# A change to a kernel

A Trainium2 kernel in Tile for eight cores. Each change is traced through the code before it is run; then its result is given, and at the end why.

## The inputs

From the reference program:

~~~python
D_MODEL = 1024
BATCH = 1
SEQ = 256
DEPTH = 2
N_A = DEPTH // 2
N_B = DEPTH - N_A
CONV_W = 3
N_HEADS = 16
HEAD_DIM = D_MODEL // N_HEADS
ATT_DIM = N_HEADS * HEAD_DIM
MOBA_BLOCK = 256
MOBA_TOP_K = 3
Q_CHUNK = 128
N_BUCKETS = 32
MAX_EXACT = N_BUCKETS // 2
REL_MAX_DIST = 128
D_FF = 2816
FFN_CONV_W = 3
EPS = 1e-6
NEG = -1e30
kernel_name = "yoco_shortconv_moba_convglu"
_drawn_inputs = setup_float32
def setup_float32(seed: int = 0) -> dict:
    key = jax.random.key(0)
    ks = jax.random.split(key, 20)
    f32 = jnp.float32
    nrm = lambda k, shape, sc: (jax.random.normal(k, shape, f32) * sc)
    gain = lambda k, shape: 1.0 + 0.05 * jax.random.normal(k, shape, f32)
    return {
        "x": jax.random.normal(ks[0], (BATCH, SEQ, D_MODEL), f32),
        "a_norm": gain(ks[1], (N_A, D_MODEL)),
        "a_w_in": nrm(ks[2], (N_A, D_MODEL, 3 * D_MODEL), D_MODEL ** -0.5),
        "a_conv": nrm(ks[3], (N_A, CONV_W, D_MODEL), CONV_W ** -0.5),
        "a_w_out": nrm(ks[4], (N_A, D_MODEL, D_MODEL), D_MODEL ** -0.5),
        "kv_norm": gain(ks[5], (D_MODEL,)),
        "w_k": nrm(ks[6], (D_MODEL, ATT_DIM), D_MODEL ** -0.5),
        "w_v": nrm(ks[7], (D_MODEL, ATT_DIM), D_MODEL ** -0.5),
        "b_norm": gain(ks[8], (N_B, D_MODEL)),
        "b_w_q": nrm(ks[9], (N_B, D_MODEL, ATT_DIM), D_MODEL ** -0.5),
        "b_w_o": nrm(ks[10], (N_B, ATT_DIM, D_MODEL), ATT_DIM ** -0.5),
        "rel_bias": nrm(ks[11], (N_BUCKETS, N_HEADS), 0.5),
        "f_norm": gain(ks[12], (DEPTH, D_MODEL)),
        "f_w_up": nrm(ks[13], (DEPTH, D_MODEL, 2 * D_FF), D_MODEL ** -0.5),
        "f_conv": nrm(ks[14], (DEPTH, FFN_CONV_W, 2 * D_FF), FFN_CONV_W ** -0.5),
        "f_conv_b": nrm(ks[15], (DEPTH, 2 * D_FF), 0.02),
        "f_w_down": nrm(ks[16], (DEPTH, D_FF, D_MODEL), D_FF ** -0.5),
        "final_norm": gain(ks[17], (D_MODEL,)),
    }
def setup_float32(seed=0):
    import zlib
    import numpy as np
    out = dict(_drawn_inputs(seed))
    spreads = {}
    factors = {'kv_norm': 5.23, 'b_norm': 8.0, 'f_conv_b': 3.465}
    for name, (base, spread) in spreads.items():
        noise = np.random.default_rng([zlib.crc32(name.encode()), seed]).standard_normal(out[name].shape)
        drawn = base * np.exp(spread * noise) if base else spread * noise
        out[name] = __import__('jax').numpy.asarray(drawn.astype(out[name].dtype))
    for name, factor in factors.items():
        out[name] = (out[name] * factor).astype(out[name].dtype)
    return out
def setup_inputs():
    return {k: jnp.asarray(v).astype(jnp.bfloat16) for k, v in setup_float32(0).items()}
~~~

## The kernel

This version passes the check below. Lines that stand in the diff are not repeated here, as marked.

~~~python
import math
import numpy as np
import ml_dtypes
import concourse.bass as bass
from concourse import masks, mybir
ACT = mybir.ActivationFunctionType
OP = mybir.AluOpType
AX = mybir.AxisListType
F32 = mybir.dt.float32
F16 = mybir.dt.float16
BF16 = mybir.dt.bfloat16
D = 1024
T = 256
NC = 8
FS = 352
DFF = 2816
MT = [128, 128, 96]
NEG = -1e30
def input_shard_spec():
    A = ("core_a", "core_b", "hbm")
    return {
        "a_conv": (None, None, A),
        "a_w_out": (None, None, A),
        "w_k": (None, A),
        "w_v": (None, A),
        "b_w_q": (None, None, A),
        "b_w_o": (None, None, A),
        "rel_bias": (None, A),
        "f_w_down": (None, A, None),
    }
def bucket_onehot():
    m = np.arange(384)
    d = 255 - m
    n = np.maximum(d, 0)
    nf = np.maximum(n, 1).astype(np.float32)
    large = 16 + (np.log(nf / np.float32(16)) / np.float32(math.log(8.0)) * 16).astype(np.int32)
    b = np.where(n < 16, n, np.minimum(large, 31))
    e = np.zeros((33, 384), np.float32)
    e[b[d >= 0], m[d >= 0]] = 1.0
    e[32, m[d < 0]] = 1.0
    return e.astype(ml_dtypes.bfloat16)
def kernel(tc, ins, outs):
    nc = tc.nc
    with tc.sbuf_pool(name="sb", bufs=1) as sb, \
         tc.sbuf_pool(name="wk", bufs=3) as wk, \
         tc.tile_pool(name="dr", bufs=1, space=bass.MemoryType.DRAM) as dr, \
         tc.psum_pool(name="pmm", bufs=4) as pmm, \
         tc.psum_pool(name="pcv", bufs=2) as pcv, \
         tc.psum_pool(name="pst", bufs=1) as pst, \
         tc.psum_pool(name="ptp", bufs=1) as ptp, \
         tc.manual_schedule():
        emit(tc, nc, ins, outs[0], sb, wk, dr, pmm, pcv, pst, ptp)
def emit(tc, nc, ins, out, sb, wk, dr, pmm, pcv, pst, ptp):
    V, S, G, PE, SP = nc.vector, nc.scalar, nc.gpsimd, nc.tensor, nc.sync
    H = 128
    SYNC = mybir.DependencyInfo(mybir.DependencyClass.Sync, mybir.DependencyReason.DATA)
    onehot = nc.inline_tensor(bucket_onehot(), name="bucket_onehot")
    def two(n, shape, dt=F16):
        return [sb.tile(shape, dt, name=f"{n}{x}") for x in "ab"]
    def ag(n):
# ... lines 61 to 70 stand in the diff
    p1_s, p1_r = two("p1s", [128, NC, H]), two("p1r", [128, NC, H])
    f_m, f_a = ag("f")
    idb = sb.tile([128, 128], BF16, name="idb")
    masks.make_identity(nc, idb[:])
    wz = sb.tile([128, 512], BF16, name="wz")
    V.memset(wz[:], 0.0)
    nra = sb.tile([8, 128], BF16, name="nra")
    xt = sb.tile([128, 2, D], BF16, name="xt")
    cm = sb.tile([3, 128], BF16, name="cm")
    for t, q in ((0, SP), (1, S)):
        q.dma_start(out=xt[:, t], in_=ins["x"][0, t * 128:(t + 1) * 128, :])
    S.dma_start(out=nra[:], in_=ins["a_norm"][0].rearrange("(c p) -> c p", p=128))
    G.dma_start(out=cm[:], in_=ins["a_conv"][0])
    onec = sb.tile([128, 1], BF16, name="onec")
    V.memset(onec[:], 1.0 / D)
    for X in range(2):
        V.memset(st4[X][:, NC], 1e-6)
    mhalf = sb.tile([128, 1], F32, name="mhalf")
    V.memset(mhalf[:], -0.5)
    dum = sb.tile([128, 1], F32, name="dum")
    V.memset(dum[:], 0.0)
    def table(fn):
        S.activation(dum[:], dum[:], fn)
    table(ACT.Silu)
    def warm(ps, n, cols=128):
        for _ in range(n):
            PE.matmul(ps[:, 0:cols], wz[:, 0:128], wz[:, 0:cols], start=True, stop=True)
    def load(dst, src, gate=None):
        d = SP.dma_start(out=dst, in_=src)
        if gate is not None:
            tc.add_manual_dep(d.ins, gate.ins.name, SYNC, reason="pace")
        return d
    pid = SP.partition_id()
    win = sb.tile([128, 3, 8, 128], BF16, name="win")
    wi = ins["a_w_in"][0].rearrange("(c p) n -> p c n", p=128)
    for j in (1, 2, 0):
        load(win[:, j], wi[:, :, bass.ds(pid * 128 + j * 1024, 128)])
    cw = sb.tile([8, 6, 128], BF16, name="cw")
    V.memset(cw[:], 0.0)
    cwf = cw[:].rearrange("r a b -> r (a b)")
    cols = lambda w: w.rearrange("(c p) n -> p c n", p=128)
    wout = sb.tile([128, 8, 128], BF16, name="wout")
    wq = sb.tile([128, 8, 128], BF16, name="wq")
    wkk = sb.tile([128, 8, 128], BF16, name="wkk")
    wv = sb.tile([128, 8, 128], BF16, name="wv")
    wo = sb.tile([128, 8, 128], BF16, name="wo")
    up = [sb.tile([128, 2, 8, FS], BF16, name=f"up{l}") for l in range(2)]
    dn = [sb.tile([128, 3, D], BF16, name=f"dn{l}") for l in range(2)]
    def load_up(l, h, q, gate=None):
        wu = cols(ins["f_w_up"][l])
        load(up[l][:, h, 4 * q:4 * q + 4], wu[:, 4 * q:4 * q + 4, bass.ds(pid * FS + h * DFF, FS)], gate)
    def load_dn(l, gate=None):
        load(dn[l][:, 0:2], ins["f_w_down"][l, 0:256].rearrange("(c p) n -> p c n", p=128), gate)
        load(dn[l][0:96, 2], ins["f_w_down"][l, 256:352], gate)
    load(wout[:], cols(ins["a_w_out"][0]))
    xo = sb.tile([128, 2, 128], BF16, name="xo")
    for h in range(2):
        load(cwf[0:6, h * 384:h * 384 + FS],
             ins["f_conv"][:].rearrange("l j n -> (l j) n")[:, bass.ds(pid * FS + h * DFF, FS)])
        load(cwf[6:8, h * 384:h * 384 + FS], ins["f_conv_b"][:, bass.ds(pid * FS + h * DFF, FS)])
    load_up(0, 0, 0)
    nrb = sb.tile([40, 128], BF16, name="nrb")
    G.dma_start(out=nrb[0:16], in_=ins["f_norm"][:].rearrange("l (c p) -> (l c) p", p=128))
    G.dma_start(out=nrb[16:24], in_=ins["kv_norm"][:].rearrange("(c p) -> c p", p=128))
    G.dma_start(out=nrb[24:32], in_=ins["b_norm"][0].rearrange("(c p) -> c p", p=128))
    G.dma_start(out=nrb[32:40], in_=ins["final_norm"][:].rearrange("(c p) -> c p", p=128))
    rbx = sb.tile([33, 2], BF16, name="rbx")
    oh = sb.tile([33, 384], BF16, name="oh")
    V.memset(rbx[:], NEG)
    G.dma_start(out=rbx[0:32], in_=ins["rel_bias"][:, :])
    G.dma_start(out=oh[:], in_=onehot[:, :])
    idh = sb.tile([128, 128], F16, name="idh")
    V.tensor_copy(idh[:], idb[:])
    idf = sb.tile([128, 128], F32, name="idf")
    V.tensor_copy(idf[:], idb[:])
    pidv = V.partition_id()
    def power(me, name, n=128):
        rt = sb.tile([n, 1], F32, name=name + "t")
        G.tensor_tensor(rt[:], me, mhalf[0:n], op=OP.pow)
        return rt
    def bcast(rt, X=0):
        pb = (ptp if X else pst).tile([128, H], F32, name="pbc", tag="tp" if X else "st")
        PE.matmul(pb[:], rt[:].to_broadcast([128, 128]), idf[:], start=True, stop=True)
        return pb
# ... lines 155 to 169 stand in the diff
    def px_t(t):
        for q in range(2):
            px = (pcv if t == 0 else pmm).tile([128, 4, H], BF16, name="px", tag="mm" if t else "cv")
            for c in range(4):
                PE.transpose(px[:, c], xt[:, t, (q * 4 + c) * 128:(q * 4 + c + 1) * 128], idb[:])
            pxs[(t, q)] = px
    px_t(0)
    pg = ptp.tile([128, 8], BF16, name="pg", tag="tp")
    PE.transpose(pg[:], nra[:], idb[0:8, 0:8])
    V.tensor_copy(gA[:], pg[:])
    px_t(1)
    rtx = {}
    for t in range(2):
        S.activation(jk[:], xt[:, t], ACT.Square, scale=1.0 / 32, accum_out=ssx[:, t:t + 1])
# ... lines 184 to 197 stand in the diff
    def bc_x(t):
        xs = slice(t * H, t * H + H)
        pb = bcast(rtx[t])
        S.activation(rb2[:, xs], pb[:], ACT.Square)
        S.copy(rb0[:, xs], pb[:])
    rbb = [sb.tile([33, 128], BF16, name=f"rbb{h}") for h in range(2)]
    cmT = sb.tile([128, 3], F32, name="cmT")
    pg3 = ptp.tile([128, 3], BF16, name="pg3", tag="tp")
    PE.transpose(pg3[:], cm[:], idb[0:3, 0:3])
    V.tensor_copy(cmT[:], pg3[:])
    pzc = pmm.tile([128, T], F32, name="pzc", tag="mm")
    warm(pzc, 5, T)
    bc_x(0)
    mm8(pzc[:], lambda c: win[:, 1, c], lambda c: xg[:, c])
    bc_x(1)
    dgm = sb.tile([128, 3, 128], F16, name="dgm")
    for j in range(3):
        S.activation(dgm[:, j], idh[:], ACT.Copy, scale=cmT[:, j:j + 1])
    t1 = sb.tile([128, T], F32, name="t1")
    t3 = sb.tile([128, T + 2], F16, name="t3")
    V.memset(t3[:, 0:2], 0.0)
    V.tensor_tensor(t1[:], pzc[:], rb2[:], op=OP.mult)
    pzh = pmm.tile([128, T], F32, name="pzh", tag="mm")
    mm8(pzh[:], lambda c: win[:, 2, c], lambda c: xg[:, c])
    vb = sb.tile([128, T], F32, name="vb")
    XS = [slice(X * H, X * H + H) for X in range(2)]
    pzb = [pcv.tile([128, H], F32, name="pzb", tag="cv") for X in range(2)]
    pzv = [pmm.tile([128, H], F32, name="pzv", tag="mm") for X in range(2)]
    for X in range(2):
        V.tensor_tensor(t3[:, 2 + X * H:2 + X * H + H], pzh[:, XS[X]], t1[:, XS[X]], op=OP.mult)
    for X in range(2):
        mm8(pzb[X][:], lambda c: win[:, 0, c], lambda c: xg[:, c, XS[X]])
        for j in range(3):
            PE.matmul(pzv[X][:], dgm[:, j], t3[:, X * H + j:X * H + j + H], start=(j == 0), stop=(j == 2))
    y_e = []
    for X in range(2):
        V.tensor_tensor(vb[:, XS[X]], pzv[X][:], rb0[:, XS[X]], op=OP.mult)
        y_e.append(V.tensor_tensor(y_m[X][:], pzb[X][:], vb[:, XS[X]], op=OP.mult))
    cT = sb.tile([128, 6, 8], F32, name="cT")
    pc = ptp.tile([128, 6, 8], BF16, name="pc", tag="tp")
    for c in range(6):
# ... lines 239 to 249 stand in the diff
        o_, s_ = dg[l][:, i * 3 + j], cT[:, i, l * 3 + j:l * 3 + j + 1]
        if eng is S:
            S.activation(o_, idh[:], ACT.Copy, scale=s_)
        elif eng is V:
            V.tensor_scalar(o_, idh[:], s_, None, op0=OP.mult)
        else:
            G.tensor_tensor(o_, idh[:], s_.to_broadcast([128, 128]), op=OP.mult)
    for h in range(2):
        G.tensor_copy(rbb[h][:], rbx[:, h:h + 1].to_broadcast([33, 128]))
    bt = []
    for h in range(2):
        pb = pmm.tile([128, 384], F32, name="pb", tag="mm")
        PE.matmul(pb[:], rbb[h][:], oh[:], start=True, stop=True)
        bs = sb.tile([128, 384], BF16, name=f"bs{h}")
        S.copy(bs[:], pb[:])
# ... lines 265 to 640 stand in the diff
~~~

## The check

Each version is built for the chip and then run in the instruction-level simulator with its race detector on. The run must end, and the outputs must be finite and agree with the reference within bounds. A version can fail by a data race, a semaphore race, a deadlock, NaN or inf, wrong values, a read of memory that it has not written, or a refusal by the build. The simulator fills memory that was never written with NaN and refuses most reads of bytes that still belong to an earlier tile. Tile gives a tile its slot at its first write; tiles of one tag take their slots in the order in which the code first writes them, while other ready work may be reordered; a deadlock over slots is found when the kernel is built.

## Change 1, to the kernel above

~~~diff
--- before.py
+++ after.py
@@ -61,10 +61,11 @@
         return two(n + "m", [128, H]), two(n + "g", [128, NC, H])
     y_m, y_a = ag("y")
     x1_s, x1_a = ag("x1")
-    x2_m, x2_a = ag("x2")
+    xk_s, xk_a = ag("xk")
+    xq_s, xq_a = ag("xq")
     o_m, o_a = ag("o")
     x3_s, x3_a = ag("x3")
-    x1_m, x3_m = two("x1r", [128, H]), two("x3r", [128, H])
+    x1_m, x2_m, x3_m = two("x1r", [128, H]), two("x2r", [128, H]), two("x3r", [128, H])
     sts = [(two(f"s{i}m", [128, 1], F32), two(f"s{i}g", [128, NC + i // 4, 1], F32)) for i in (1, 2, 3, 4)]
     st4 = sts[3][1]
     p0_s, p0_r = two("p0s", [128, NC, H]), two("p0r", [128, NC, H])
@@ -155,15 +156,26 @@
     def mm8(ps, w, xa):
         for c in range(8):
             PE.matmul(ps, w(c), xa(c), start=(c == 0), stop=(c == 7))
+    us = [[sb.tile([128, T + 2], F16, name=f"us{i}_{l}") for i in range(6)] for l in range(2)]
+    for l in range(2):
+        for i in range(6):
+            G.memset(us[l][i][:, 0:2], 0.0)
+    every = [*y_a, *x1_a, *p0_r, *xk_a, *xq_a, *o_a, *x3_a, *p1_r, *f_a] + [t for s in sts for t in s[1]]
+    coll = tc.collective(replica_groups=[list(range(8))], shared_outs=[e[:, 0:NC] if e in st4 else e[:] for e in every], sems=26)
+    cc = coll.__enter__()
+    idx = [0]
+    def exch(dst, src, **kw):
+        s = cc.sems[idx[0]]
+        idx[0] += 1
+        inc = cc.remote_dma_broadcast_einops(dst, src, remote_sem=s, **kw)
+        cc.wait_inc(s, inc, acquire=[dst])
+    AG = dict(repeat="R p f -> S p R f")
+    A2A = dict(rearrange="R p S f -> S p R f")
     gA = sb.tile([128, 8], F32, name="gA")
     xg = sb.tile([128, 8, T], F16, name="xg")
     ssx = sb.tile([128, 2], F32, name="ssx")
     mex = sb.tile([128, 2], F32, name="mex")
     jk = sb.tile([128, D], BF16, name="jk")
-    us = [[sb.tile([128, T + 2], F16, name=f"us{i}_{l}") for i in range(6)] for l in range(2)]
-    for l in range(2):
-        for i in range(6):
-            G.memset(us[l][i][:, 0:2], 0.0)
     pw = pmm.tile([128, 512], F32, name="pw", tag="mm")
     warm(pw, 5, 512)
     pxs = {}
@@ -184,14 +196,13 @@
     def x_rstd(t):
         V.tensor_scalar(mex[:, t:t + 1], ssx[:, t:t + 1], 1e-6, None, op0=OP.add)
         rtx[t] = power(mex[:, t:t + 1], f"rx{t}")
-    for q in range(2):
-        for t in range(2):
-            V.tensor_tensor(xg[:, 4 * q:4 * q + 4, t * H:t * H + H], pxs[(t, q)][:],
-                            gA[:, 4 * q:4 * q + 4].unsqueeze(2).to_broadcast([128, 4, H]), op=OP.mult)
-            if (q, t) == (0, 0):
-                x_rstd(0)
-            if (q, t) == (1, 0):
-                x_rstd(1)
+    for c in range(4, 8):
+        S.activation(xg[:, c, H:T], pxs[(1, 1)][:, c - 4], ACT.Copy, scale=gA[:, c:c + 1])
+    for q, t in ((0, 0), (0, 1), (1, 0)):
+        V.tensor_tensor(xg[:, 4 * q:4 * q + 4, t * H:t * H + H], pxs[(t, q)][:],
+                        gA[:, 4 * q:4 * q + 4].unsqueeze(2).to_broadcast([128, 4, H]), op=OP.mult)
+        if t == 0:
+            x_rstd(q)
     V.tensor_copy(xo[:], xt[:, :, bass.ds(pidv * 128, 128)])
     rb0 = sb.tile([128, T], F32, name="rb0")
     rb2 = sb.tile([128, T], F32, name="rb2")
@@ -239,11 +250,9 @@
         PE.transpose(pc[:, c], cw[:, c], idb[0:8, 0:8])
     S.copy(cT[:], pc[:])
     gT = sb.tile([128, 40], F32, name="gT")
-    gB = sb.tile([128, 16], BF16, name="gB")
     pg2 = ptp.tile([128, 40], BF16, name="pg2", tag="tp")
     PE.transpose(pg2[:], nrb[:], idb[0:40, 0:40])
     S.copy(gT[:], pg2[:])
-    S.copy(gB[:], pg2[:, 16:32])
     dg = [sb.tile([128, 18, 128], F16, name=f"dg{l}") for l in range(2)]
     def diag(eng, l, h, m, j):
         i = h * 3 + m
@@ -265,376 +274,335 @@
         scr = dr.tile([128, 384], BF16, name=f"scr{h}")
         b_t = sb.tile([128, T], BF16, name=f"bt{h}")
         bt.append((b_t, scr, bs))
-    every = [*y_a, *x1_a, *p0_r, *x2_a, *o_a, *x3_a, *p1_r, *f_a] + [t for s in sts for t in s[1]]
-    with tc.collective(replica_groups=[list(range(8))], shared_outs=[e[:, 0:NC] if e in st4 else e[:] for e in every], sems=24) as cc:
-        idx = [0]
-        def exch(dst, src, **kw):
-            s = cc.sems[idx[0]]
-            idx[0] += 1
-            inc = cc.remote_dma_broadcast_einops(dst, src, remote_sem=s, **kw)
-            cc.wait_inc(s, inc, acquire=[dst])
-        AG = dict(repeat="R p f -> S p R f")
-        A2A = dict(rearrange="R p S f -> S p R f")
-        for X in range(2):
-            exch(y_a[X][:], y_m[X][:], **AG)
-        load_up(0, 0, 1, y_e[1])
-        for m, j in ((0, 0), (0, 1), (0, 2), (1, 0)):
-            diag(G, 0, 0, m, j)
-        gown = sb.tile([128, 3], F32, name="gown")
-        for i, o in enumerate((0, 8, 32)):
-            V.tensor_copy(gown[:, i:i + 1], gT[:, bass.ds(pidv + o, 1)])
-        gkv, gb = gB[:, 0:8], gB[:, 8:16]
-        for m, j in ((1, 1), (1, 2), (2, 0), (2, 1), (2, 2)):
-            diag(V, 0, 0, m, j)
-        acts = [[sb.tile([128, 3, H], F16, name=f"act{l}{X}") for X in range(2)] for l in range(2)]
-        sgs = [[sb.tile([128, 3, H], F16, name=f"sg{l}{X}") for X in range(2)] for l in range(2)]
-        def publish(ps, st, X, payload, recv, raw=None, gain=None):
-            sq = wk.tile([128, H], BF16, name="sq")
-            if gain is None:
-                e = V.tensor_copy(payload[:], ps[:])
-            else:
-                e = V.tensor_scalar(payload[:], ps[:], gain, None, op0=OP.mult)
+    for X in range(2):
+        exch(y_a[X][:], y_m[X][:], **AG)
+    load_up(0, 0, 1, y_e[1])
+    for m, j in ((0, 0), (0, 1), (0, 2), (1, 0)):
+        diag(G, 0, 0, m, j)
+    gown = sb.tile([128, 5], F32, name="gown")
+    for i, o in enumerate((0, 8, 32, 16, 24)):
+        V.tensor_copy(gown[:, i:i + 1], gT[:, bass.ds(pidv + o, 1)])
+    for m, j in ((1, 1), (1, 2), (2, 0), (2, 1), (2, 2)):
+        diag(V, 0, 0, m, j)
+    acts = [[sb.tile([128, 3, H], F16, name=f"act{l}{X}") for X in range(2)] for l in range(2)]
+    sgs = [[sb.tile([128, 3, H], F16, name=f"sg{l}{X}") for X in range(2)] for l in range(2)]
+    def publish(ps, st, X, outs_, raw):
+        sq = wk.tile([128, H], BF16, name="sq")
+        for payload, recv, gain in outs_:
+            e = V.tensor_scalar(payload[:], ps[:], gain, None, op0=OP.mult)
             exch(recv[:], payload[:], **AG)
-            S.activation(sq[:], ps[:], ACT.Square)
-            if raw is not None:
-                S.copy(raw[:], ps[:])
-            def rest():
-                pq = pst.tile([128, 1], F32, name="pss", tag="st")
-                PE.matmul(pq[:], sq[:], onec[:], start=True, stop=True)
-                d = V.tensor_scalar(st[0][X][:], pq[:], 1.25e-7, None, op0=OP.add)
-                exch(st[1][X][:], st[0][X][:], **AG)
-                return d
-            return e, rest
-        def rstd(st, X, name):
-            me = sb.tile([128, 1], F32, name=name + "e")
-            V.tensor_reduce(me[:], st[1][X][:].rearrange("p r o -> p (r o)"), axis=AX.X, op=OP.add)
-            return power(me[:], name)
-        def spread(rt, name, X=0):
-            rb = sb.tile([128, H], F32, name=name + "b")
-            S.copy(rb[:], bcast(rt, X)[:])
-            return rb
-        def up_mm(l, X, h, m, xa, ps=None):
-            n = MT[m]
-            if ps is None:
-                ps = pmm.tile([128, H], F32, name="pu", tag="mm")
-            mm8(ps[0:n], lambda c: up[l][:, h, c, m * 128:m * 128 + n], lambda c: xa[X][:, c])
-            return ps
-        def up_evac(l, X, h, m, ps, rb):
-            n = MT[m]
-            V.tensor_tensor(us[l][h * 3 + m][0:n, 2 + X * H:2 + X * H + H], ps[0:n], rb[0:n], op=OP.mult)
-        def conv_tile(l, X, h, m):
-            n, i = MT[m], h * 3 + m
-            pn = pcv.tile([128, H], F32, name="pcn", tag="cv")
-            for j in range(3):
-                PE.matmul(pn[0:n], dg[l][0:n, i * 3 + j, 0:n], us[l][i][0:n, X * H + j:X * H + j + H],
-                          start=(j == 0), stop=(j == 2))
+        S.activation(sq[:], ps[:], ACT.Square)
+        S.copy(raw[:], ps[:])
+        def rest():
+            pq = pst.tile([128, 1], F32, name="pss", tag="st")
+            PE.matmul(pq[:], sq[:], onec[:], start=True, stop=True)
+            d = V.tensor_scalar(st[0][X][:], pq[:], 1.25e-7, None, op0=OP.add)
+            exch(st[1][X][:], st[0][X][:], **AG)
+            return d
+        return e, rest
+    def rstd(st, X, name):
+        me = sb.tile([128, 1], F32, name=name + "e")
+        V.tensor_reduce(me[:], st[1][X][:].rearrange("p r o -> p (r o)"), axis=AX.X, op=OP.add)
+        return power(me[:], name)
+    def spread(rt, name, X=0):
+        rb = sb.tile([128, H], F32, name=name + "b")
+        S.copy(rb[:], bcast(rt, X)[:])
+        return rb
+    def up_mm(l, X, h, m, xa, ps=None):
+        n = MT[m]
+        if ps is None:
+            ps = pmm.tile([128, H], F32, name="pu", tag="mm")
+        mm8(ps[0:n], lambda c: up[l][:, h, c, m * 128:m * 128 + n], lambda c: xa[X][:, c])
+        return ps
+    def up_evac(l, X, h, m, ps, rb):
+        n = MT[m]
+        V.tensor_tensor(us[l][h * 3 + m][0:n, 2 + X * H:2 + X * H + H], ps[0:n], rb[0:n], op=OP.mult)
+    def conv_tile(l, X, h, m):
+        n, i = MT[m], h * 3 + m
+        pn = pcv.tile([128, H], F32, name="pcn", tag="cv")
+        for j in range(3):
+            PE.matmul(pn[0:n], dg[l][0:n, i * 3 + j, 0:n], us[l][i][0:n, X * H + j:X * H + j + H],
+                      start=(j == 0), stop=(j == 2))
+        if h == 0:
+            return S.activation(sgs[l][X][0:n, m], pn[0:n], ACT.Silu, bias=cT[0:n, i, 6 + l:7 + l])
+        return V.scalar_tensor_tensor(acts[l][X][0:n, m], pn[0:n], cT[0:n, i, 6 + l:7 + l], sgs[l][X][0:n, m],
+                                      op0=OP.add, op1=OP.mult)
+    class Down:
+        def __init__(self, l, X, grp, dest):
+            self.l, self.X, self.grp, self.dest = l, X, grp, dest
+            self.pd = [pmm.tile([128, grp, H], F32, name="pd", tag="mm") for _ in range(8 // grp)]
+        def rows(self, k):
+            l, X, grp = self.l, self.X, self.grp
+            n = MT[k]
+            for m in range(8):
+                PE.matmul(self.pd[m // grp][:, m % grp], dn[l][0:n, k, m * 128:(m + 1) * 128], acts[l][X][0:n, k],
+                          start=(k == 0 and m % grp == 0), stop=(k == 2), skip_group_check=True)
+                if k == 2 and m % grp == grp - 1:
+                    i = m // grp
+                    e = (S.copy if i % 2 else V.tensor_copy)(self.dest[:, m + 1 - grp:m + 1], self.pd[i][:])
+            return e if k == 2 else None
+    def send0(X):
+        exch(p0_r[X][:], p0_s[X][:], **A2A)
+    def send1(X):
+        exch(p1_r[X][:], p1_s[X][:], **A2A)
+    def col_proj(X, w, xa, resid, hot=0):
+        ps = pmm.tile([128, H], F32, name="pp", tag="mm")
+        warm(ps, hot)
+        PE.matmul(ps[:], resid[0], resid[1], start=True, stop=False)
+        for c in range(8):
+            PE.matmul(ps[:], w[:, c], xa[:, c], start=False, stop=(c == 7))
+        return ps
+    def fold(recv, resid_ap, hot=0):
+        ps = pmm.tile([128, H], F32, name="pf", tag="mm")
+        warm(ps, hot)
+        PE.matmul(ps[:], idh[:], resid_ap, start=True, stop=False)
+        for r in range(8):
+            PE.matmul(ps[:], idh[:], recv[:, r], start=False, stop=(r == 7))
+        return ps
+    ps = col_proj(0, wout, y_a[0], (xo[:, 0], idb[:]), 4)
+    _, restA = publish(ps, sts[0], 0, [(x1_s[0], x1_a[0], gown[:, 0:1])], x1_m[0])
+    ps = col_proj(1, wout, y_a[1], (xo[:, 1], idb[:]))
+    pu0 = pmm.tile([128, H], F32, name="pu", tag="mm")
+    warm(pu0, 3)
+    restA()
+    e, restB = publish(ps, sts[0], 1, [(x1_s[1], x1_a[1], gown[:, 0:1])], x1_m[1])
+    warm(pu0, 6)
+    e = restB()
+    for h, q in ((1, 0), (1, 1)):
+        load_up(0, h, q, e)
+    for b_t, scr, bs in bt:
+        load(scr[:], bs[:])
+    load_dn(0)
+    load(wq[:], cols(ins["b_w_q"][0]))
+    for b_t, scr, bs in bt:
+        flat = scr[:].rearrange("p n -> (p n)")
+        load(b_t[:], flat[127:127 + 128 * 383].rearrange("(p s) -> p s", s=383)[:, 0:T])
+    load(wkk[:], cols(ins["w_k"]))
+    for m in range(2):
+        for j in range(3):
+            diag(S, 0, 1, m, j)
+    warm(pu0, 1)
+    def ups(l, X, h, m, xa, rb):
+        ps = up_mm(l, X, h, m, xa)
+        up_evac(l, X, h, m, ps, rb)
+    pa = [up_mm(0, 0, 0, 0, x1_a, pu0)]
+    rtA = rstd(sts[0], 0, "ra0")
+    pa += [up_mm(0, 0, 0, 1, x1_a)]
+    rtB = rstd(sts[0], 1, "rb0")
+    rbA = spread(rtA, "ra0")
+    pa += [up_mm(0, 0, 0, 2, x1_a)]
+    for m in range(3):
+        up_evac(0, 0, 0, m, pa[m], rbA)
+    pb_ = [up_mm(0, 1, 0, 0, x1_a)]
+    rbB = spread(rtB, "rb0", 1)
+    for j in range(3):
+        diag(S, 0, 1, 2, j)
+    pb_ += [up_mm(0, 1, 0, 1, x1_a)]
+    up_evac(0, 1, 0, 0, pb_[0], rbB)
+    conv_tile(0, 0, 0, 0)
+    pb_ += [up_mm(0, 1, 0, 2, x1_a)]
+    up_evac(0, 1, 0, 1, pb_[1], rbB)
+    conv_tile(0, 0, 0, 1)
+    up_evac(0, 1, 0, 2, pb_[2], rbB)
+    for m in range(3):
+        for j in range(3):
+            diag(G, 1, 0, m, j)
+    ups(0, 0, 1, 0, x1_a, rbA)
+    conv_tile(0, 0, 0, 2)
+    ups(0, 0, 1, 1, x1_a, rbA)
+    conv_tile(0, 0, 1, 0)
+    ups(0, 0, 1, 2, x1_a, rbA)
+    conv_tile(0, 0, 1, 1)
+    dA = Down(0, 0, 2, p0_s[0])
+    dA.rows(0)
+    conv_tile(0, 0, 1, 2)
+    dA.rows(1)
+    conv_tile(0, 1, 0, 0)
+    g = dA.rows(2)
+    send0(0)
+    load(wv[:], cols(ins["w_v"]), g)
+    for m in range(2):
+        for j in range(3):
+            diag(G, 1, 1, m, j)
+    conv_tile(0, 1, 0, 1)
+    ups(0, 1, 1, 0, x1_a, rbB)
+    conv_tile(0, 1, 0, 2)
+    table(ACT.Exp)
+    ups(0, 1, 1, 1, x1_a, rbB)
+    conv_tile(0, 1, 1, 0)
+    ups(0, 1, 1, 2, x1_a, rbB)
+    conv_tile(0, 1, 1, 1)
+    ps = fold(p0_r[0], x1_m[0][:])
+    e, restA = publish(ps, sts[1], 0, [(xk_s[0], xk_a[0], gown[:, 3:4]), (xq_s[0], xq_a[0], gown[:, 4:5])], x2_m[0])
+    conv_tile(0, 1, 1, 2)
+    dB = Down(0, 1, 2, p0_s[1])
+    dB.rows(0)
+    restA()
+    dB.rows(1)
+    g = dB.rows(2)
+    send0(1)
+    load(wo[:], cols(ins["b_w_o"][0]), g)
+    q16 = sb.tile([128, T], F16, name="q16")
+    k16 = sb.tile([128, T], F16, name="k16")
+    v16 = sb.tile([128, 2, 128], F16, name="v16")
+    def qkv(X):
+        xk, xq = xk_a[X], xq_a[X]
+        pk = pmm.tile([128, H], F32, name="pk", tag="mm")
+        warm(pk, 4 if X == 0 else 0)
+        mm8(pk[:], lambda c: wkk[:, c], lambda c: xk[:, c])
+        rt = rstd(sts[1], X, f"r2{X}")
+        pv = pmm.tile([128, H], F32, name="pv", tag="mm")
+        mm8(pv[:], lambda c: xk[:, c], lambda c: wv[:, c])
+        rb = spread(rt, f"r2{X}")
+        pq = pmm.tile([128, H], F32, name="pq", tag="mm")
+        mm8(pq[:], lambda c: wq[:, c], lambda c: xq[:, c])
+        return pq, pk, pv, rt, rb
+    def attn_s(X, pq, pk, pv, rt, rb, mid):
+        n = H * (X + 1)
+        xs = slice(X * H, X * H + H)
+        s = [pcv.tile([128, T], F32, name="s", tag="cv") for _ in range(2)]
+        for h in range(2):
+            PE.matmul(s[h][:, 0:n], idb[:], bt[h][0][:, T - n:T], start=True, stop=False)
+        V.tensor_tensor(k16[:, xs], pk[:], rb[:], op=OP.mult)
+        V.scalar_tensor_tensor(q16[:, xs], pq[:], 0.125, rb[:], op0=OP.mult, op1=OP.mult)
+        S.activation(v16[:, X], pv[:], ACT.Copy, scale=rt[:])
+        mid()
+        for h in range(2):
+            hs = slice(64 * h, 64 * h + 64)
+            PE.matmul(s[h][:, 0:n], q16[hs, xs], k16[hs, 0:n], start=False, stop=True)
+        mx = wk.tile([128, 2], F32, name="mx")
+        e = wk.tile([128, 2, T], F16, name="e")
+        sm = wk.tile([128, 2], F32, name="sm")
+        for h in range(2):
+            V.tensor_reduce(mx[:, h:h + 1], s[h][:, 0:n], axis=AX.X, op=OP.max, negate=True)
+            S.activation(e[:, h, 0:n], s[h][:, 0:n], ACT.Exp, bias=mx[:, h:h + 1], accum_out=sm[:, h:h + 1])
             if h == 0:
-                return S.activation(sgs[l][X][0:n, m], pn[0:n], ACT.Silu, bias=cT[0:n, i, 6 + l:7 + l])
-            return V.scalar_tensor_tensor(acts[l][X][0:n, m], pn[0:n], cT[0:n, i, 6 + l:7 + l], sgs[l][X][0:n, m],
-                                          op0=OP.add, op1=OP.mult)
-        class Down:
-            def __init__(self, l, X, grp, dest):
-                self.l, self.X, self.grp, self.dest = l, X, grp, dest
-                self.pd = [pmm.tile([128, grp, H], F32, name="pd", tag="mm") for _ in range(8 // grp)]
-                for p in self.pd:
-                    PE.matmul(p[:].rearrange("p m t -> p (m t)"), wz[:, 0:128], wz[:, 0:grp * H], start=True, stop=True)
-            def rows(self, k):
-                l, X, grp = self.l, self.X, self.grp
-                n = MT[k]
-                for m in range(8):
-                    PE.matmul(self.pd[m // grp][:, m % grp], dn[l][0:n, k, m * 128:(m + 1) * 128], acts[l][X][0:n, k],
-                              start=False, stop=(k == 2), skip_group_check=True)
-                    if k == 2 and m % grp == grp - 1:
-                        i = m // grp
-                        e = (S.copy if i % 2 else V.tensor_copy)(self.dest[:, m + 1 - grp:m + 1], self.pd[i][:])
-                return e if k == 2 else None
-        def send0(X):
-            exch(p0_r[X][:], p0_s[X][:], **A2A)
-        def send1(X):
-            exch(p1_r[X][:], p1_s[X][:], **A2A)
-        def col_proj(X, w, xa, resid, hot=0):
-            ps = pmm.tile([128, H], F32, name="pp", tag="mm")
-            warm(ps, hot)
-            PE.matmul(ps[:], resid[0], resid[1], start=True, stop=False)
-            for c in range(8):
-                PE.matmul(ps[:], w[:, c], xa[:, c], start=False, stop=(c == 7))
-            return ps
-        def fold(recv, resid_ap, hot=0):
-            ps = pmm.tile([128, H], F32, name="pf", tag="mm")
-            warm(ps, hot)
-            PE.matmul(ps[:], idh[:], resid_ap, start=True, stop=False)
-            for r in range(8):
-                PE.matmul(ps[:], idh[:], recv[:, r], start=False, stop=(r == 7))
-            return ps
-        ps = col_proj(0, wout, y_a[0], (xo[:, 0], idb[:]), 4)
-        _, restA = publish(ps, sts[0], 0, x1_s[0], x1_a[0], x1_m[0], gown[:, 0:1])
-        ps = col_proj(1, wout, y_a[1], (xo[:, 1], idb[:]))
-        pu0 = pmm.tile([128, H], F32, name="pu", tag="mm")
-        warm(pu0, 3)
-        restA()
-        e, restB = publish(ps, sts[0], 1, x1_s[1], x1_a[1], x1_m[1], gown[:, 0:1])
-        warm(pu0, 6)
-        e = restB()
-        for h, q in ((1, 0), (1, 1)):
-            load_up(0, h, q, e)
-        for b_t, scr, bs in bt:
-            load(scr[:], bs[:])
-        load_dn(0)
-        load(wq[:], cols(ins["b_w_q"][0]))
-        for b_t, scr, bs in bt:
-            flat = scr[:].rearrange("p n -> (p n)")
-            load(b_t[:], flat[127:127 + 128 * 383].rearrange("(p s) -> p s", s=383)[:, 0:T])
-        load(wkk[:], cols(ins["w_k"]))
-        for m in range(2):
-            for j in range(3):
-                diag(S, 0, 1, m, j)
-        warm(pu0, 1)
-        def ups(l, X, h, m, xa, rb):
-            ps = up_mm(l, X, h, m, xa)
-            up_evac(l, X, h, m, ps, rb)
-        wqs = sb.tile([128, 8, 128], F16, name="wqs")
-        wks = sb.tile([128, 8, 128], F16, name="wks")
-        wvs = sb.tile([128, 8, 128], F16, name="wvs")
-        def prep_attn(w_s, w_r, gg, cs, eng=V):
-            if eng is S:
-                for c in cs:
-                    S.activation(w_s[:, c], w_r[:, c], ACT.Copy, scale=gT[:, gg + c:gg + c + 1])
-            else:
-                n = len(cs)
-                cs = slice(cs[0], cs[0] + n)
-                V.tensor_tensor(w_s[:, cs], w_r[:, cs], gB[:, gg - 16:gg - 8][:, cs].unsqueeze(2).to_broadcast([128, n, 128]),
-                                op=OP.mult)
-        pa = [up_mm(0, 0, 0, 0, x1_a, pu0)]
-        rtA = rstd(sts[0], 0, "ra0")
-        pa += [up_mm(0, 0, 0, 1, x1_a)]
-        rtB = rstd(sts[0], 1, "rb0")
-        pa += [up_mm(0, 0, 0, 2, x1_a)]
-        rbA = spread(rtA, "ra0")
-        for m in range(3):
-            up_evac(0, 0, 0, m, pa[m], rbA)
-        pb_ = [up_mm(0, 1, 0, 0, x1_a)]
-        rbB = spread(rtB, "rb0", 1)
-        for j in range(3):
-            diag(S, 0, 1, 2, j)
-        pb_ += [up_mm(0, 1, 0, 1, x1_a)]
-        up_evac(0, 1, 0, 0, pb_[0], rbB)
-        conv_tile(0, 0, 0, 0)
-        pb_ += [up_mm(0, 1, 0, 2, x1_a)]
-        up_evac(0, 1, 0, 1, pb_[1], rbB)
-        conv_tile(0, 0, 0, 1)
-        up_evac(0, 1, 0, 2, pb_[2], rbB)
-        for m in range(3):
-            for j in range(3):
-                diag(G, 1, 0, m, j)
-        ups(0, 0, 1, 0, x1_a, rbA)
-        conv_tile(0, 0, 0, 2)
-        ups(0, 0, 1, 1, x1_a, rbA)
-        conv_tile(0, 0, 1, 0)
-        ups(0, 0, 1, 2, x1_a, rbA)
-        conv_tile(0, 0, 1, 1)
-        dA = Down(0, 0, 4, p0_s[0])
-        dA.rows(0)
-        conv_tile(0, 0, 1, 2)
-        dA.rows(1)
-        conv_tile(0, 1, 0, 0)
-        g = dA.rows(2)
-        send0(0)
-        load(wv[:], cols(ins["w_v"]), g)
-        for m in range(2):
-            for j in range(3):
-                diag(G, 1, 1, m, j)
-        prep_attn(wqs, wq, 24, range(0, 2))
-        conv_tile(0, 1, 0, 1)
-        ups(0, 1, 1, 0, x1_a, rbB)
-        prep_attn(wqs, wq, 24, range(2, 4))
-        conv_tile(0, 1, 0, 2)
-        table(ACT.Exp)
-        prep_attn(wks, wkk, 16, range(0, 4), S)
-        ups(0, 1, 1, 1, x1_a, rbB)
-        prep_attn(wqs, wq, 24, range(4, 6))
-        conv_tile(0, 1, 1, 0)
-        ups(0, 1, 1, 2, x1_a, rbB)
-        prep_attn(wqs, wq, 24, range(6, 8))
-        conv_tile(0, 1, 1, 1)
-        ps = fold(p0_r[0], x1_m[0][:])
-        e, restA = publish(ps, sts[1], 0, x2_m[0], x2_a[0])
-        conv_tile(0, 1, 1, 2)
-        prep_attn(wks, wkk, 16, range(4, 6))
-        dB = Down(0, 1, 4, p0_s[1])
-        dB.rows(0)
-        restA()
-        dB.rows(1)
-        prep_attn(wks, wkk, 16, range(6, 8))
-        g = dB.rows(2)
-        send0(1)
-        prep_attn(wvs, wv, 16, range(4, 8), S)
-        load(wo[:], cols(ins["b_w_o"][0]), g)
-        q16 = sb.tile([128, T], F16, name="q16")
-        k16 = sb.tile([128, T], F16, name="k16")
-        v16 = sb.tile([128, 2, 128], F16, name="v16")
-        def qkv(X):
-            xa = x2_a[X]
-            pq = pmm.tile([128, H], F32, name="pq", tag="mm")
-            warm(pq, 4 if X == 0 else 0)
-            mm8(pq[:], lambda c: wqs[:, c], lambda c: xa[:, c])
-            rt = rstd(sts[1], X, f"r2{X}")
-            if X == 0:
-                prep_attn(wvs, wv, 16, range(0, 4))
-            pk = pmm.tile([128, H], F32, name="pk", tag="mm")
-            mm8(pk[:], lambda c: wks[:, c], lambda c: xa[:, c])
-            pv = pmm.tile([128, H], F32, name="pv", tag="mm")
-            mm8(pv[:], lambda c: xa[:, c], lambda c: wvs[:, c])
-            return pq, pk, pv, rt
-        def attn_s(X, pq, pk, pv, rt, mid):
-            n = H * (X + 1)
-            xs = slice(X * H, X * H + H)
-            s = [pcv.tile([128, T], F32, name="s", tag="cv") for _ in range(2)]
-            for h in range(2):
-                PE.matmul(s[h][:, 0:n], idb[:], bt[h][0][:, T - n:T], start=True, stop=False)
-            rb = spread(rt, f"r2{X}")
-            V.scalar_tensor_tensor(q16[:, xs], pq[:], 0.125, rb[:], op0=OP.mult, op1=OP.mult)
-            if X:
-                mid()
-            V.tensor_tensor(k16[:, xs], pk[:], rb[:], op=OP.mult)
-            S.activation(v16[:, X], pv[:], ACT.Copy, scale=rt[:])
-            if not X:
-                mid()
-            for h in range(2):
-                hs = slice(64 * h, 64 * h + 64)
-                PE.matmul(s[h][:, 0:n], q16[hs, xs], k16[hs, 0:n], start=False, stop=True)
-            mx = wk.tile([128, 2], F32, name="mx")
-            e = wk.tile([128, 2, T], F16, name="e")
-            sm = wk.tile([128, 2], F32, name="sm")
-            for h in range(2):
-                V.tensor_reduce(mx[:, h:h + 1], s[h][:, 0:n], axis=AX.X, op=OP.max, negate=True)
-                S.activation(e[:, h, 0:n], s[h][:, 0:n], ACT.Exp, bias=mx[:, h:h + 1], accum_out=sm[:, h:h + 1])
-                if h == 0:
-                    fin["d"] = fin["r"]()
-            return e, sm
-        def attn_p(X, e, sm, hot, rs_=None):
-            po = pmm.tile([128, H], F32, name="po", tag="mm")
-            warm(po, hot)
-            n = H * (X + 1)
-            rs = wk.tile([128, 2], F32, name="rs")
-            p = wk.tile([128, 2, T], F16, name="p")
-            V.reciprocal(rs[:], sm[:])
-            pts = []
-            for h in range(2):
-                V.tensor_scalar(p[:, h, 0:n], e[:, h, 0:n], rs[:, h:h + 1], None, op0=OP.mult)
-            if rs_:
-                fin["rt"] = rs_()
-            for h in range(2):
-                ppt = (ptp if h == 0 else pcv).tile([128, 2, 128], F16, name="ppt", tag="tp" if h == 0 else "cv")
-                for kt in range(X + 1):
-                    PE.transpose(ppt[:, kt], p[:, h, kt * 128:(kt + 1) * 128], idh[:])
-                pt = wk.tile([128, 2, 128], F16, name="pt")
-                (S.copy if h else V.tensor_copy)(pt[:, 0:X + 1], ppt[:, 0:X + 1])
-                pts.append(pt)
-            return po, pts
-        def attn_o(X, po, pts):
-            for h in range(2):
-                hs = slice(64 * h, 64 * h + 64)
-                for kt in range(X + 1):
-                    PE.matmul(po[hs], v16[:, kt, hs], pts[h][:, kt], start=(kt == 0), stop=(kt == X), skip_group_check=True)
-            e = V.tensor_copy(o_m[X][:], po[:])
-            exch(o_a[X][:], o_m[X][:], **AG)
-            return e
-        fin = {}
-        def midA():
-            ps = fold(p0_r[1], x1_m[1][:])
-            fin["e"], fin["r"] = publish(ps, sts[1], 1, x2_m[1], x2_a[1])
-        def midB():
-            ps = col_proj(0, wo, o_a[0], (idh[:], x2_m[0][:]))
-            fin["e"], fin["r"] = publish(ps, sts[2], 0, x3_s[0], x3_a[0], x3_m[0], gown[:, 1:2])
-        qA = qkv(0)
-        for j in range(3):
-            diag(G, 1, 1, 2, j)
-        sA = attn_s(0, *qA, midA)
-        for q in range(2):
-            load_up(1, 0, q, fin["d"])
-        gfb = sb.tile([128, 128], F32, name="gfb")
-        pgf = pst.tile([128, H], F32, name="pgf", tag="st")
-        PE.matmul(pgf[:], gown[:, 2:3].to_broadcast([128, 128]), idf[:], start=True, stop=True)
-        S.copy(gfb[:], pgf[:])
-        pA = attn_p(0, *sA, 10)
-        oe = attn_o(0, *pA)
-        for q in range(2):
-            load_up(1, 1, q, oe)
-        qB = qkv(1)
-        sB = attn_s(1, *qB, midB)
-        load_dn(1, fin["d"])
-        pu0 = pmm.tile([128, H], F32, name="pu", tag="mm")
-        warm(pu0, 8)
-        pa = [up_mm(1, 0, 0, 0, x3_a, pu0)]
-        pB = attn_p(1, *sB, 0, lambda: rstd(sts[2], 0, "ra1"))
-        pa += [up_mm(1, 0, 0, 1, x3_a)]
-        oe = attn_o(1, *pB)
-        rbA = spread(fin["rt"], "ra1")
-        table(ACT.Silu)
-        up_evac(1, 0, 0, 0, pa[0], rbA)
-        up_evac(1, 0, 0, 1, pa[1], rbA)
-        ups(1, 0, 0, 2, x3_a, rbA)
-        conv_tile(1, 0, 0, 0)
-        ps = col_proj(1, wo, o_a[1], (idh[:], x2_m[1][:]))
-        _, restB = publish(ps, sts[2], 1, x3_s[1], x3_a[1], x3_m[1], gown[:, 1:2])
-        ups(1, 0, 1, 0, x3_a, rbA)
-        conv_tile(1, 0, 0, 1)
-        restB()
-        ups(1, 0, 1, 1, x3_a, rbA)
-        conv_tile(1, 0, 0, 2)
-        ups(1, 0, 1, 2, x3_a, rbA)
-        conv_tile(1, 0, 1, 0)
-        conv_tile(1, 0, 1, 1)
-        dA = Down(1, 0, 4, p1_s[0])
-        dA.rows(0)
-        conv_tile(1, 0, 1, 2)
-        rtB = rstd(sts[2], 1, "rb1")
-        dA.rows(1)
-        pb_ = up_mm(1, 1, 0, 0, x3_a)
-        dA.rows(2)
-        send1(0)
-        rbB = spread(rtB, "rb1")
-        up_evac(1, 1, 0, 0, pb_, rbB)
-        ups(1, 1, 0, 1, x3_a, rbB)
-        ups(1, 1, 0, 2, x3_a, rbB)
-        conv_tile(1, 1, 0, 0)
-        ups(1, 1, 1, 0, x3_a, rbB)
-        conv_tile(1, 1, 0, 1)
-        ups(1, 1, 1, 1, x3_a, rbB)
-        def final(X):
-            ps = pmm.tile([128, H], F32, name="pf", tag="mm")
-            warm(ps, 12 * X)
-            PE.matmul(ps[:], x3_m[X][:], idh[:], start=True, stop=False)
-            for r in range(8):
-                PE.matmul(ps[:], p1_r[X][:, r], idh[:], start=False, stop=(r == 7))
-            V.tensor_tensor(f_m[X][:], ps[:], gfb[:], op=OP.mult)
-            exch(f_a[X][:], f_m[X][:], **AG)
-            sq = wk.tile([128, H], BF16, name="sq")
-            S.activation(sq[:], ps[:], ACT.Square, scale=1.0 / 32, accum_out=sts[3][0][X][:])
-            exch(st4[X][:, 0:NC], sts[3][0][X][:], **AG)
-            def rest():
-                me = sb.tile([128, 1], F32, name=f"mf{X}")
-                V.tensor_reduce(me[:], st4[X][:].rearrange("p r o -> p (r o)"), axis=AX.X, op=OP.add)
-                return power(me[:], f"rf{X}")
-            def scale(rf):
-                ot = sb.tile([128, D], BF16, name=f"ot{X}")
-                fa = f_a[X][:].rearrange("p r f -> p (r f)")
-                V.tensor_scalar(ot[:, 0:896], fa[:, 0:896], rf[:], None, op0=OP.mult)
-                S.activation(ot[:, 896:], fa[:, 896:], ACT.Copy, scale=rf[:])
-                SP.dma_start(out=out[0, X * H:(X + 1) * H], in_=ot[:])
-            return rest, scale
-        restA, scaleA = final(0)
-        conv_tile(1, 1, 0, 2)
-        conv_tile(1, 1, 1, 0)
-        ups(1, 1, 1, 2, x3_a, rbB)
-        conv_tile(1, 1, 1, 1)
-        dB = Down(1, 1, 2, p1_s[1])
-        dB.rows(0)
-        conv_tile(1, 1, 1, 2)
-        rf = restA()
-        dB.rows(1)
-        dB.rows(2)
-        send1(1)
-        scaleA(rf)
-        restB, scaleB = final(1)
-        scaleB(restB())
+                fin["d"] = fin["r"]()
+        return e, sm
+    def attn_p(X, e, sm, hot):
+        po = pmm.tile([128, H], F32, name="po", tag="mm")
+        warm(po, hot)
+        n = H * (X + 1)
+        rs = wk.tile([128, 2], F32, name="rs")
+        p = wk.tile([128, 2, T], F16, name="p")
+        V.reciprocal(rs[:], sm[:])
+        pts = []
+        for h in range(2):
+            V.tensor_scalar(p[:, h, 0:n], e[:, h, 0:n], rs[:, h:h + 1], None, op0=OP.mult)
+        for h in range(2):
+            ppt = (ptp if h == 0 else pcv).tile([128, 2, 128], F16, name="ppt", tag="tp" if h == 0 else "cv")
+            for kt in range(X + 1):
+                PE.transpose(ppt[:, kt], p[:, h, kt * 128:(kt + 1) * 128], idh[:])
+            pt = wk.tile([128, 2, 128], F16, name="pt")
+            (S.copy if h else V.tensor_copy)(pt[:, 0:X + 1], ppt[:, 0:X + 1])
+            pts.append(pt)
+        return po, pts
+    def attn_o(X, po, pts):
+        for h in range(2):
+            hs = slice(64 * h, 64 * h + 64)
+            for kt in range(X + 1):
+                PE.matmul(po[hs], v16[:, kt, hs], pts[h][:, kt], start=(kt == 0), stop=(kt == X), skip_group_check=True)
+        e = V.tensor_copy(o_m[X][:], po[:])
+        exch(o_a[X][:], o_m[X][:], **AG)
+        return e
+    fin = {}
+    def midA():
+        ps = fold(p0_r[1], x1_m[1][:])
+        fin["e"], fin["r"] = publish(ps, sts[1], 1, [(xk_s[1], xk_a[1], gown[:, 3:4]), (xq_s[1], xq_a[1], gown[:, 4:5])], x2_m[1])
+    def midB():
+        ps = col_proj(0, wo, o_a[0], (idh[:], x2_m[0][:]))
+        fin["e"], fin["r"] = publish(ps, sts[2], 0, [(x3_s[0], x3_a[0], gown[:, 1:2])], x3_m[0])
+    qA = qkv(0)
+    for j in range(3):
+        diag(G, 1, 1, 2, j)
+    sA = attn_s(0, *qA, midA)
+    for q in range(2):
+        load_up(1, 0, q, fin["d"])
+    gfb = sb.tile([128, 128], F32, name="gfb")
+    pgf = pst.tile([128, H], F32, name="pgf", tag="st")
+    PE.matmul(pgf[:], gown[:, 2:3].to_broadcast([128, 128]), idf[:], start=True, stop=True)
+    S.copy(gfb[:], pgf[:])
+    pA = attn_p(0, *sA, 10)
+    oe = attn_o(0, *pA)
+    for q in range(2):
+        load_up(1, 1, q, oe)
+    qB = qkv(1)
+    sB = attn_s(1, *qB, midB)
+    load_dn(1, fin["d"])
+    pu0 = pmm.tile([128, H], F32, name="pu", tag="mm")
+    warm(pu0, 8)
+    pa = [up_mm(1, 0, 0, 0, x3_a, pu0)]
+    fin["rt"] = rstd(sts[2], 0, "ra1")
+    pB = attn_p(1, *sB, 0)
+    rbA = spread(fin["rt"], "ra1")
+    pa += [up_mm(1, 0, 0, 1, x3_a)]
+    oe = attn_o(1, *pB)
+    table(ACT.Silu)
+    up_evac(1, 0, 0, 0, pa[0], rbA)
+    up_evac(1, 0, 0, 1, pa[1], rbA)
+    ups(1, 0, 0, 2, x3_a, rbA)
+    conv_tile(1, 0, 0, 0)
+    ups(1, 0, 1, 0, x3_a, rbA)
+    ps = col_proj(1, wo, o_a[1], (idh[:], x2_m[1][:]))
+    _, restB = publish(ps, sts[2], 1, [(x3_s[1], x3_a[1], gown[:, 1:2])], x3_m[1])
+    conv_tile(1, 0, 0, 1)
+    restB()
+    ups(1, 0, 1, 1, x3_a, rbA)
+    conv_tile(1, 0, 0, 2)
+    ups(1, 0, 1, 2, x3_a, rbA)
+    rtB = rstd(sts[2], 1, "rb1")
+    conv_tile(1, 0, 1, 0)
+    conv_tile(1, 0, 1, 1)
+    dA = Down(1, 0, 4, p1_s[0])
+    dA.rows(0)
+    conv_tile(1, 0, 1, 2)
+    dA.rows(1)
+    rbB = spread(rtB, "rb1")
+    pb_ = up_mm(1, 1, 0, 0, x3_a)
+    dA.rows(2)
+    send1(0)
+    up_evac(1, 1, 0, 0, pb_, rbB)
+    ups(1, 1, 0, 1, x3_a, rbB)
+    ups(1, 1, 0, 2, x3_a, rbB)
+    conv_tile(1, 1, 0, 0)
+    ups(1, 1, 1, 0, x3_a, rbB)
+    conv_tile(1, 1, 0, 1)
+    ups(1, 1, 1, 1, x3_a, rbB)
+    def final(X):
+        ps = pmm.tile([128, H], F32, name="pf", tag="mm")
+        warm(ps, 12 * X)
+        PE.matmul(ps[:], x3_m[X][:], idh[:], start=True, stop=False)
+        for r in range(8):
+            PE.matmul(ps[:], p1_r[X][:, r], idh[:], start=False, stop=(r == 7))
+        V.tensor_tensor(f_m[X][:], ps[:], gfb[:], op=OP.mult)
+        exch(f_a[X][:], f_m[X][:], **AG)
+        sq = wk.tile([128, H], BF16, name="sq")
+        S.activation(sq[:], ps[:], ACT.Square, scale=1.0 / 32, accum_out=sts[3][0][X][:])
+        exch(st4[X][:, 0:NC], sts[3][0][X][:], **AG)
+        def rest():
+            me = sb.tile([128, 1], F32, name=f"mf{X}")
+            V.tensor_reduce(me[:], st4[X][:].rearrange("p r o -> p (r o)"), axis=AX.X, op=OP.add)
+            return power(me[:], f"rf{X}")
+        def scale(rf):
+            ot = sb.tile([128, D], BF16, name=f"ot{X}")
+            fa = f_a[X][:].rearrange("p r f -> p (r f)")
+            V.tensor_scalar(ot[:, 0:896], fa[:, 0:896], rf[:], None, op0=OP.mult)
+            S.activation(ot[:, 896:], fa[:, 896:], ACT.Copy, scale=rf[:])
+            SP.dma_start(out=out[0, X * H:(X + 1) * H], in_=ot[:])
+        return rest, scale
+    restA, scaleA = final(0)
+    conv_tile(1, 1, 0, 2)
+    conv_tile(1, 1, 1, 0)
+    ups(1, 1, 1, 2, x3_a, rbB)
+    conv_tile(1, 1, 1, 1)
+    dB = Down(1, 1, 2, p1_s[1])
+    dB.rows(0)
+    conv_tile(1, 1, 1, 2)
+    rf = restA()
+    dB.rows(1)
+    dB.rows(2)
+    send1(1)
+    scaleA(rf)
+    restB, scaleB = final(1)
+    scaleB(restB())
+    coll.__exit__(None, None, None)
~~~

### Trace

**Step 1. The hunks.**
- Declarations: `x2_m, x2_a = ag("x2")` goes; `ag("xk")`, `ag("xq")` and `x2_m` as `two("x2r", ...)` come.
- Setup: the `us` memsets move up; the collective is entered by `__enter__` before the x path; `sems` goes from 24 to 26; `every` lists `xk_a`, `xq_a`.
- Norm of x: the evacuation of `pxs[(1, 1)]` moves to S, and the V loop has three trips.
- `gB` goes.
- Body: dedented. `publish` takes a list of payloads; `Down` drops its zeroing matmuls; layer 0 uses grp 2; `gown` has five columns; `prep_attn` and `wqs/wks/wvs` go; `qkv` uses raw weights; several `rstd` and `spread` calls move; `__exit__` ends the function.

**Step 2. Names and space.** The new tiles are named xkma/b, xkga/b, xqma/b, xqga/b and x2ra/b, and none repeats a printed name. Each gathered tile is 8 × 128 × 2 = 2048 bytes. Four replace two, so 4 KiB is added, with about 1 KiB of small tiles, while the three scaled weights free 6 KiB. Space shrinks slightly.

**Step 3. Semaphore count.** Each `exch` consumes one `cc.sems[idx[0]]`. They are y 2, x1 2, s1 2, p0 2, xk 2, xq 2, s2 2, o 2, x3 2, s3 2, p1 2, f 2, s4 2. That is 26, indices 0 to 25, equal to `sems=26`. No semaphore serves two transfers, so one increment cannot meet another's wait.

**Step 4. Early entry.** Could a peer write a shared buffer while something local still writes it? The lists in `every` are destinations of `exch` only, except `st4`, whose column `NC` is set by `V.memset(st4[X][:, NC], 1e-6)`. The shared part is `e[:, 0:NC]`, so those bytes are disjoint. All are `sb` tiles with their own tag and no reuse, so no earlier tile holds them. `us` is defined before its first reader and is not shared. The entry's own internals are not printed; the old body already issued DMAs and matmuls inside the context.

**Step 5. xg coverage.** S writes c = 4..7, tokens 128:256. V writes (q,t) = (0,0), (0,1), (1,0). Together these four blocks fill `xg`. Does `x_rstd` still run for both halves? The first trip has t = 0, q = 0 and calls `x_rstd(0)`; the second has t = 1; the last has q = 1, t = 0 and calls `x_rstd(1)`. Both `ssx` columns come from the Square loop above. `scale=gA[:, c:c + 1]` is an F32 per-partition column, and ScalarE may read PSUM. The tiles that S and V read are separate PSUM tiles, hence separate banks.

**Step 6. Gains.** `nrb` rows are f_norm 0:16, kv 16:24, b 24:32, final 32:40. The loop `(0, 8, 32, 16, 24)` puts kv in column 3 and b in column 4. `publish` for layer-0 output uses `gown[:, 3:4]` for xk and `gown[:, 4:5]` for xq. Column 2 still feeds `gfb`. The gain multiplies feature rows before gathering, which equals scaling the weight rows, so k, v take kv_norm and q takes b_norm. `sq` comes from unscaled `ps`, so the rms is of x2. The magnitudes suit F16.

**Step 7. x2_m.** It is read in `midB` and in `col_proj(1, wo, ...)` as the residual. Who writes it? `S.copy(raw[:], ps[:])`, with `raw` = `x2_m[X]`, unscaled. It is written for X = 0 before `midB`, and for X = 1 in `midA`, before both reads.

**Step 8. Down without zeroing.** Is the bank stale? For k = 0, grp = 2, m = 0 has start true, m = 1 false, m = 2 true in the next tile. The Trainium skill's PSUM page states that a first matmul clears the written-bits of the whole 2 KiB bank on the quadrants written, and a matmul without the flag overwrites where the bit is clear. m = 1 therefore overwrites columns 128:256, which are disjoint from m = 0. In rows k = 1 and 2, start is false everywhere, so both accumulate. For grp = 4, m = 0 and 4 start, and 4 × 128 × 4 bytes fill exactly one bank. All outputs span 128 partitions, even at K = 96. MATMULs complete in program order, so the clear precedes the others. Nothing stale survives.

**Step 9. pmm slots, four in all.** `Down(0, 0, 2, ...)` takes all four, at their first writes in `rows(0)`. Between `rows(0)` and `rows(2)` only `conv_tile` runs, on `pcv`. The earlier `pu` tiles are released by `up_evac`, issued beforehand on V. `Down(0, 1, 2, ...)` follows the fold `ps`, whose readers (two V scales, S Square, S copy) all precede the rows; `restA` uses `pst`. `Down(1, 0, 4, ...)` holds two while `pb_` takes a third. The last `Down` of four follows `final(0)`, whose readers are already issued. No cycle.

**Step 10. Attention slots.** `qkv(0)` takes pk, pv, pq and `midA` takes the fourth. `po` takes a freed slot: pk's is released by the `k16` operation, which precedes `mid()`. In the second half pk, pv, pq and pp are followed by pu0, pa1, po and pu, each released by a read issued earlier. `rs` and `p` keep three buffers.

**Step 11. pst, one slot.** From the `restA()` after layer 0's `dB.rows(0)` on, the order is pss, pbc in `qkv(0)`, pss, `pgf`, pbc in `qkv(1)`, pss, pbc for ra1, pss, pbc for rb1. Each reader on S or V is issued right after its matmul. `rtB`'s reduce sits after `restB()`, whose V operation and exchange feed it, and before `spread(rtB, "rb1")`. `rstd(sts[2], 0, "ra1")` follows `fin["r"]()` inside `attn_s(1)`. Could V block ahead of its producer? No, in both cases the producing V instruction stands earlier in the queue.

**Step 12. Layer-0 moved spread and raw weights.** `rbA` now lies between pa 1 and pa 2, after `rtA` exists, and is read only later. `wkk`, `wq` and `wv` are loaded before `qkv` reads them. A BF16 weight against F16 data is the pairing that `up_mm` makes too. `v16` scales by `rt`, one value per token partition, and `pv` has tokens on partitions.

**Step 13. Forecast.** No fault was found on the printed lines. The riskiest new access is the accumulation into `pd` without zeroing; `start=(k == 0 and m % grp == 0)` closes it, by clearing each bank once before any other write. A remaining doubt is the unprinted behaviour of the early-entered collective. A pass is expected.

Verdict before the run: it passes the check (chance of passing: 83 in 100).

### Result

The version passed the check.

## Why change 1 passed

A near version deadlocked:

~~~text
concourse.bass_interp.DeadlockException: Deadlock detected!
Tile pu_1207 (needed by I-1208, InstMatmult from kernel.py::158) is waiting for a slot of tag 'mm' of pool 'pmm' (bufs=4); all of that tag's slots are held by pd_1178, pd_1179, pd_1180, pd_1181.
If the tiles on a line above must be live at the same time, raise bufs= for their tag or give some of them another tag.
Core 0, ins I-1209, InstMatmult from kernel.py::158 deadlocked waiting for instruction I-1208, InstMatmult from kernel.py::158 to start in instruction I-1209
Core 0, ins I-1210, InstMatmult from kernel.py::158 deadlocked waiting for instruction I-1209, InstMatmult from kernel.py::158 to start in instruction I-1210
[cut]
~~~

From that version to this one:

~~~diff
--- before.py
+++ after.py
@@ -554,5 +554,5 @@
     conv_tile(1, 0, 1, 0)
     conv_tile(1, 0, 1, 1)
-    dA = Down(1, 0, 2, p1_s[0])
+    dA = Down(1, 0, 4, p1_s[0])
     dA.rows(0)
     conv_tile(1, 0, 1, 2)
~~~

The tightest place is the `mm` tag of `pmm`, which has four slots. In layer 1, `dA = Down(1, 0, 4, p1_s[0])` makes `8 // grp` = 2 tiles of one full bank each (4 × 128 × 4 = 2048 bytes). `dA.rows(0)` first writes both, and they stay live until the copies in `dA.rows(2)`. Between `dA.rows(1)` and `dA.rows(2)` stands `pb_ = up_mm(1, 1, 0, 0, x3_a)`, which asks for one more `mm` tile. Two plus one fits in four.

The near version had `Down(1, 0, 2, p1_s[0])`: four `pd` tiles. Its message names `pu_1207` waiting while `pd_1178, pd_1179, pd_1180, pd_1181` hold every slot. The copies that would free them need the k = 2 matmuls, which stand behind the `pu` matmul in the tensor engine's program order, so the cycle closes. The message names the waiting tile and the four holders; the code gives the order that closes the cycle.

The two `Down` calls of layer 0 may use grp 2 because only `conv_tile` (`pcv`) and `restA` (`pst`) run between their `rows(0)` and `rows(2)`. The last, `Down(1, 1, 2, p1_s[1])`, has only `conv_tile` and `restA`, which takes no PSUM.

On a chip. No chip run of this version is shown, and a pass in the simulator leaves that open.

The trace in hindsight. Step 9 decided it: "`Down(1, 0, 4, ...)` holds two while `pb_` takes a third" is the exact count that separates this version from the deadlocked one, though the last step named the unzeroed accumulation as the riskiest place instead.

Step 2's "about 1 KiB of small tiles" bears a recount. The new small tiles are four sends and two residuals of 256 bytes against two old `x2_m`, so 1 KiB net holds; the step stands. 

Step 4 left the collective's entry unseen, and the last step kept it as a doubt; the pass settles it for the simulator. Step 8's reliance on the written-bits agrees with the PSUM page.

To carry over. When the group size of an accumulator held across several calls changes, count its tiles plus the tiles of the same tag that must be live at the same time before its evacuation, and compare that sum with `bufs`.
